# A change to a kernel

A Trainium2 kernel in Tile. Each change is traced through the code before it is run; then its result is given, and at the end why.

## The inputs

From the reference program:

~~~python
D_MODEL = 1024
BATCH = 1
SEQ = 512
DEPTH = 1
GM_W = 512
GM_GROUPS = 4
GM_CHUNK = 128
ML_H = 4
ML_DH = 128
ML_W = ML_H * ML_DH
ML_CHUNK = 64
CONV_K = 4
NSA_H = 8
NSA_G = 2
NSA_R = NSA_H // NSA_G
NSA_DH = 64
NSA_W = NSA_H * NSA_DH
NSA_KV = NSA_G * NSA_DH
NSA_NB = 3
CMP_BLOCK = 32
CMP_STRIDE = 16
SEL_BLOCK = 64
TOP_N = 8
WINDOW = 512
NSA_QC = 32
N_BRANCH = 3
D_FF = 4 * D_MODEL
EPS = 1e-6
NEG = -1e30
BIG = 1e4
F32 = jnp.float32
SPLIT_SIZES = (GM_W, GM_W, ML_W, ML_W, ML_W, ML_W, ML_H, ML_H, NSA_W, NSA_KV, NSA_KV, NSA_KV, NSA_KV, NSA_KV, NSA_KV, NSA_H * NSA_NB, D_MODEL, D_MODEL, D_MODEL)
P_TOTAL = sum(SPLIT_SIZES)
kernel_name = 'hybrid_gmlp_mlstm_nsa_block'
_first_inputs = setup_inputs
_narrow_inputs = setup_inputs
~~~

The reference program's inputs, by name, type and shape:

~~~text
x: float32 [1, 512, 1024]
c: float32 [1, 1024]
g_norm1: float32 [1, 1024]
g_norm2: float32 [1, 1024]
w_ada: float32 [1, 1024, 6144]
b_ada: float32 [1, 6144]
w_in: float32 [1, 1024, 7456]
gm_ln_g: float32 [1, 512]
gm_ln_b: float32 [1, 512]
gm_ws: float32 [1, 4, 128, 128]
gm_bs: float32 [1, 4, 128]
ml_conv_w: float32 [1, 4, 1024]
ml_conv_b: float32 [1, 1024]
ml_gate_b: float32 [1, 8]
ml_norm_g: float32 [1, 512]
nsa_pe_k: float32 [1, 32, 64]
nsa_pe_v: float32 [1, 32, 64]
nsa_phi_k1: float32 [1, 2048, 64]
nsa_phi_k2: float32 [1, 64, 64]
nsa_phi_v1: float32 [1, 2048, 64]
nsa_phi_v2: float32 [1, 64, 64]
w_up_a: float32 [1, 512, 1024]
w_up_b: float32 [1, 512, 1024]
w_up_c: float32 [1, 512, 1024]
w_out: float32 [1, 1024, 1024]
w_mlp1: float32 [1, 1024, 4096]
w_mlp2: float32 [1, 4096, 1024]
g_final: float32 [1024]
~~~

## The kernel

This version passes the check below. Parts that the changes do not touch are left out, as marked.

~~~python
from contextlib import ExitStack
import concourse.bass as bass
import concourse.tile as tile
from concourse import mybir
from concourse.masks import make_identity
from concourse._compat import with_exitstack
F32 = mybir.dt.float32
F32R = mybir.dt.float32r
AF = mybir.ActivationFunctionType
ALU = mybir.AluOpType
AX = mybir.AxisListType
P = 128
S = 512
D = 1024
KD = D // P
NT = S // P
FF = 4096
NF = FF // P
EPS = 1e-6
NEG = -1e33
GELU_C = 0.7978845608028654
GELU_A = 0.044715
ML_SCALE = 128.0 ** -0.5
FILL_AT = (2,3,4,4)
DVE_HI = True
SB_BUFS = 3
PRE_FILL = 16
SPLIT_SB = (0,1)
SLOPES = [2.0 ** (-(h + 1)) for h in range(8)]
V_C, V_G1, V_G2, V_SH1, V_SC1, V_SH2, V_SC2, V_CB, V_CW, V_PEK, V_PEV, V_LNG, V_LNB, V_NG, V_N = (
    0, 8, 16, 24, 32, 40, 48, 56, 64, 96, 128, 160, 164, 168, 172)
R_GB, R_BS = 0, 8
ZT_NKC, ZT_NVC, ZT_GU, ZT_MQK, ZT_SIG = 0, 1, 2, 6, 14
def boff(tb):
    return tb * (tb + 1) // 2 * P
def doff(sb):
    return [0, 512, 896, 1152][sb]
@with_exitstack
def trunk_kernel(ctx: ExitStack, tc: tile.TileContext, x, vecs, rows, late_rows, ada1, w_ada,
                 w_early, w_zt, w_tok, w_small, phi1, phi2, ws_t, w_up, w_out, w_m1, w_m2, out):
    nc = tc.nc
    V, A, G, T = nc.vector, nc.scalar, nc.gpsimd, nc.tensor
    const = ctx.enter_context(tc.tile_pool(name="const", bufs=1))
    stream = ctx.enter_context(tc.tile_pool(name="stream", bufs=2))
    small = ctx.enter_context(tc.tile_pool(name="small", bufs=2))
    psum = ctx.enter_context(tc.tile_pool(name="psum", bufs=2, space=bass.MemoryType.PSUM))
    work = ctx.enter_context(tc.tile_pool(name="work", bufs=1))
    nsa_scope, first_scope, win_scope, gm_scope, ml_scope = [ExitStack() for _ in range(5)]
    nsa = nsa_scope.enter_context(tc.tile_pool(name="nsa", bufs=1, reuse_waits="tile"))
    first = first_scope.enter_context(tc.tile_pool(name="first", bufs=1, reuse_waits="tile"))
    SLOTS = {"h": 16, "yc": 8, "kv": 20, "mr": 8}
    def page(tag, name, dt=F32, width=S):
        t = work.tile([P, 520 if tag == "kv" else S], dt, name=name, tag=tag, bufs=SLOTS[tag])
        return t[:, :width]
    def temp(pool, name, tag, bufs, dt=F32, width=S):
        return pool.tile([P, width], dt, name=name, tag=tag, bufs=bufs)
    def bank(tag, name):
        return psum.tile([P, 512], F32, name=name, tag=tag)
    def f(ap):
        return ap.bitcast(F32)
    def split(hi, lo, src, scale=None):
        if scale is None:
            A.copy(hi, src)
            V.tensor_tensor(lo, src, f(hi), op=ALU.subtract)
        else:
            A.activation(hi, src, AF.Copy, scale=scale)
            V.scalar_tensor_tensor(lo, src, scale, f(hi), op0=ALU.mult, op1=ALU.subtract)
    def load(src, cols):
        raw = stream.tile([P, D], F32, name="w_raw", tag="raw", bufs=3)
        nc.sync.dma_start(raw[:, :cols], src)
        return raw[:, :cols]
    def chunk(src, cols=D, pool_lo=False, dve_hi=False):
        raw = load(src, cols)
        hi = stream.tile([P, D], F32R, name="w_hi", tag="hi")[:, :cols]
        lo = stream.tile([P, D], F32R, name="w_lo", tag="lo")[:, :cols]
        V.tensor_copy(hi, raw) if dve_hi else A.copy(hi, raw)
        (G if pool_lo else V).tensor_tensor(lo, raw, f(hi), op=ALU.subtract)
        return hi, lo
    def mm3(ps, ah, al, bh, bl, first, last):
        T.matmul(ps, ah, bh, start=first, stop=False)
        T.matmul(ps, ah, bl, start=False, stop=False)
        T.matmul(ps, al, bh, start=False, stop=last)
    def rstd_of(ss, n, name, scale=1.0 / D):
        r = small.tile([P, n], F32, name=name)
        V.tensor_scalar(r, ss, scale, EPS, op0=ALU.mult, op1=ALU.add)
        G.tensor_tensor(r, r, mhalf[:, 0:r.shape[1]], op=ALU.pow)
        return r
    def tsl(tb):
        return slice(tb * P, (tb + 1) * P)
    vec = const.tile([P, V_N], F32, name="vec")
    nc.sync.dma_start(vec, vecs)
    xt = []
    for tb in range(NT):
        pr = []
        for hf in range(2):
            t = page("kv", "x_in")
            nc.sync.dma_start(t, x[tsl(tb), hf * 512:(hf + 1) * 512])
            pr.append(t)
        xt.append(pr)
    ident = const.tile([P, P], F32, name="ident")
    make_identity(nc, ident)
    mhalf = const.tile([P, 16], F32, name="mhalf")
    G.memset(mhalf, -0.5)
    ones = const.tile([P, P], F32, name="ones")
    V.memset(ones, 1.0)
    cond = const.tile([P, KD], F32, name="cond")
    cth = small.tile([P, KD], F32, name="cth")
    A.activation(cth, vec[:, V_C:V_C + 8], AF.Tanh, scale=0.5)
    V.scalar_tensor_tensor(cth, cth, 1.0, vec[:, V_C:V_C + 8], op0=ALU.add, op1=ALU.mult)
    V.tensor_scalar(cond, cth, 0.5, None, op0=ALU.mult)
    bsc1 = nsa.tile([P, 8], F32, name="bsc1")
    V.tensor_scalar(bsc1, vec[:, V_SC1:V_SC1 + 8], 1.0, None, op0=ALU.add)
    ss1 = small.tile([P, NT, 2], F32, name="ss1")
    xT = [first.tile([P, 4, S], F32, name=f"xT{hf}") for hf in range(2)]
    for tb in range(NT):
        for hf in range(2):
# ... lines 117 to 123 left out
            if hf == 0:
                A.activation(junk, xi, AF.Square, accum_out=ss1[:, tb, 0:1])
                V.tensor_copy(dst, src)
            else:
                V.scalar_tensor_tensor(junk, xi, 1.0, xi, op0=ALU.mult, op1=ALU.mult, accum_out=ss1[:, tb, 1:2])
                A.copy(dst, src)
    ssum = small.tile([P, NT], F32, name="ssum")
    V.tensor_tensor(ssum, ss1[:, :, 0], ss1[:, :, 1], op=ALU.add)
    r1 = rstd_of(ssum, NT, "r1")
    rb = first.tile([P, S], F32, name="rb")
    dg = first.tile([P, S], F32, name="dg")
    for tb in range(NT):
# ... lines 136 to 139 left out
    def early_mod(j):
        raws = []
        for q in range(4):
            raw = temp(first, "ada_raw", "ada", 8)
            nc.sync.dma_start(raw, ada1[j][:, q * 512:(q + 1) * 512])
            raws += [raw[:, 0:256], raw[:, 256:512]]
        ws_early[j] = chunk(w_early[j], 768, pool_lo=True)
        if j == 0:
            accs_[j] = [(w, cond[:, k:k + 1]) for k, w in enumerate(raws)]
            return
        acc = temp(first, "ada_acc", "acc", 2, width=D)
        prod = [acc[:, i * 256:(i + 1) * 256] for i in (1, 2, 3)]
        acc = acc[:, 0:256]
        for k, w in enumerate(raws):
            if k in (3, 5, 7):
                A.activation(prod[(k - 3) // 2], w, AF.Copy, scale=cond[:, k:k + 1])
            elif k == 0:
                V.tensor_scalar(acc, w, cond[:, 0:1], None, op0=ALU.mult)
            else:
                V.scalar_tensor_tensor(acc, w, cond[:, k:k + 1], acc, op0=ALU.mult, op1=ALU.add)
        G.tensor_tensor(prod[0], prod[0], prod[1], op=ALU.add)
        G.tensor_tensor(prod[0], prod[0], prod[2], op=ALU.add)
        V.tensor_tensor(acc, acc, prod[0], op=ALU.add)
        accs_[j] = [(acc, ones[:, 0:1])]
    def early_h(j):
        tp = bank("T", "ada_T")
        ts_ = accs_.pop(j)
        for i, (a, c_) in enumerate(ts_):
            for u in range(2):
                T.matmul(tp[:, u:u + 1], a[:, u * P:(u + 1) * P], c_, start=i == 0 and u == 0,
                         stop=i == len(ts_) - 1 and u == 1)
        if j == 0:
            rp = bank("T", "r_T")
            T.matmul(rp, ones, dg, start=True, stop=True)
            A.copy(rb, rp)
        ab = small.tile([P, 2], F32, name="ab")
# ... lines 176 to 180 left out
        A.activation(hi, h, AF.Identity, bias=ab[:, 1:2])
# ... lines 182 to 184 left out
    with tc.manual_schedule(engines={mybir.EngineType.PE}):
        early_mod(0)
        early_h(0)
        for j in range(KD):
            wh, wl = ws_early.pop(j)
            if j + 1 < KD:
                early_mod(j + 1)
            for i in range(6):
                T.matmul(early[i], wh[:, tsl(i)], hh[j], start=j == 0, stop=False)
            if j + 1 < KD:
                early_h(j + 1)
            for i in range(6):
                T.matmul(early[i], wh[:, tsl(i)], hl[j], start=False, stop=False)
                T.matmul(early[i], wl[:, tsl(i)], hh[j], start=False, stop=j == KD - 1)
    master = nsa.tile([P, 512], F32, name="master")
    G.iota(master, pattern=[[1, 512]], base=-384, channel_multiplier=-1, allow_small_or_imprecise_dtypes=True)
    G.affine_select(out=master, in_=master, pattern=[[-1, 512]], compare_op=ALU.is_ge, fill=NEG, base=384,
                    channel_multiplier=1)
    cmaster = nsa.tile([P, NT, 32], F32, name="cmaster")
    G.iota(cmaster, pattern=[[-128, NT], [16, 32]], base=0, channel_multiplier=-1,
           allow_small_or_imprecise_dtypes=True)
    G.tensor_scalar(cmaster, cmaster, 15.5, None, op0=ALU.add)
    G.affine_select(out=cmaster, in_=cmaster, pattern=[[128, NT], [-16, 32]], compare_op=ALU.is_ge, fill=NEG,
                    base=-31, channel_multiplier=1)
    flag = const.tile([P, 1], F32, name="flag")
    G.memset(flag, 1.0)
    G.affine_select(out=flag, in_=flag, pattern=[[0, 1]], compare_op=ALU.is_ge, fill=0.0, base=-31,
                    channel_multiplier=1)
    dmask = const.tile([P, P], F32, name="dmask")
    G.memset(dmask, 0.0)
    G.affine_select(out=dmask, in_=dmask, pattern=[[1, P]], compare_op=ALU.is_ge, fill=-NEG, base=0,
                    channel_multiplier=-1)
    p2 = nsa.tile([64, 192], F32, name="p2")
    nc.sync.dma_start(p2, phi2)
    gb = nsa.tile([P, 8], F32, name="gb")
    nc.sync.dma_start(gb, rows[R_GB:R_GB + 8].partition_broadcast(P))
    def zt(n, pool_lo=False, tag="mm"):
        wh, wl = chunk(w_zt[n], D, pool_lo)
        ps = bank(tag, "zt")
        for k in range(KD):
            mm3(ps, wh[:, tsl(k)], wl[:, tsl(k)], hh[k], hl[k], k == 0, k == KD - 1)
        return ps
    def ztok(n, evac, pool_lo=True):
        ps = [bank("mm", "ztok") for _ in range(2)]
        for c in range(2):
            wh, wl = chunk(w_tok[n * 2 + c], D, pool_lo)
            for tb in range(NT):
                o = ps[tb // 2][:, (tb % 2) * 256:(tb % 2) * 256 + 256]
                for kk in range(4):
                    k = 4 * c + kk
                    ws_ = slice(kk * 256, (kk + 1) * 256)
                    T.matmul(o, hh[k][:, tsl(tb)], wh[:, ws_], start=k == 0 and tb % 2 == 0, stop=False)
                    T.matmul(o, hl[k][:, tsl(tb)], wh[:, ws_], start=False, stop=False)
                    T.matmul(o, hh[k][:, tsl(tb)], wl[:, ws_], start=False, stop=k == KD - 1 and tb % 2 == 1)
            if c == 0:
                yield 1
        for tb in range(NT):
# ... lines 242 to 251 left out
    def evac_q(h):
        ps = early[h // 2]
        r = (h % 2) * 64
        o = 64 - r
        A.activation(Q2[h][r:r + 64, :], ps[r:r + 64, :], AF.Copy, scale=0.125)
        V.scalar_tensor_tensor(Q2[h][o:o + 64, :], ps[r:r + 64, :], 0.125, f(Q2[h][r:r + 64, :]), op0=ALU.mult,
                               op1=ALU.subtract)
    def evac_k(br, g):
        ps = early[4 + br]
        r = g * 64
        o = 64 - r
        A.copy(Khh[br, g][r:r + 64, :], ps[r:r + 64, :])
        A.copy(Khh[br, g][o:o + 64, :], ps[r:r + 64, :])
        V.tensor_tensor(Kll[br, g][r:r + 64, :], ps[r:r + 64, :], f(Khh[br, g][r:r + 64, :]), op=ALU.subtract)
        V.tensor_copy(Kll[br, g][o:o + 64, :], f(Kll[br, g][r:r + 64, :]))
# ... lines 267 to 272 left out
    kch = nsa.tile([P, 64], F32R, name="kch")
    kcl = nsa.tile([P, 64], F32R, name="kcl")
    wins = {}
    first_scope.close()
    cw = win_scope.enter_context(tc.tile_pool(name="cw", bufs=1, reuse_waits="tile"))
    def windows(n, ps, pe):
        w = temp(cw, "win", "win", 2, width=D).rearrange("p (m g c) -> p m g c", m=16, g=2)
        G.memset(w[:, :, :, 31:32], 0.0)
        for g in range(2):
            r = g * 64
            for p_ in range(2):
                for half in range(2):
                    src = ps[r:r + 64, :].rearrange("d (c m p) -> d p m c", m=8, p=2)[
                        :, p_, :, half:half + 31]
                    pev = vec[r:r + 64, pe:pe + 32].rearrange("d (m p) -> d p m", p=2)[
                        :, p_, half * 8:half * 8 + 8].unsqueeze(2).to_broadcast([64, 8, 31])
                    V.tensor_tensor(w[p_ * 64:p_ * 64 + 64, half * 8:half * 8 + 8, g, 0:31], src, pev, op=ALU.add)
        wins[n] = halves("win_r", w.rearrange("p m g c -> p m (g c)"), V)
    def halves(name, src, eng):
        t = temp(cw, name, name, 2, F32R, width=2 * D).rearrange("p (m s c) -> p m s c", m=16, s=2)
        A.copy(t[:, :, 0, :], src)
        eng.tensor_tensor(t[:, :, 1, :], src, f(t[:, :, 0, :]), op=ALU.subtract)
        return t
    phis = []
    def compress(n):
# ... lines 298 to 301 left out
        hs = small.tile([64, 64], F32, name="c_hid")
        t1 = small.tile([64, 64], F32, name="c_t1")
# ... lines 304 to 306 left out
        V.tensor_tensor(t1, hs, hs, op=ALU.mult)
        V.tensor_scalar(t1, t1, GELU_A, 1.0, op0=ALU.mult, op1=ALU.add)
        V.tensor_tensor(t1, t1, hs, op=ALU.mult)
        A.activation(t1, t1, AF.Tanh, scale=GELU_C)
        V.scalar_tensor_tensor(t1, t1, 1.0, hs, op0=ALU.add, op1=ALU.mult)
        V.tensor_scalar(hs, t1, 0.5, None, op0=ALU.mult)
        if n == 0:
            kp = bank("S", "kcmp")
            T.matmul(kp[:, :64], p2[:, 0:128], hs, start=True, stop=True)
            split(kch, kcl, kp[:, :64])
            return
        for g in range(2):
            hr = small.tile([64, 4, 32], F32, name="c_rep")
# ... lines 320 to 322 left out
            vv = nsa.tile([P, 128], F32R, name=f"vc{g}")
# ... lines 324 to 330 left out
    V32 = [nsa.tile([P, 2, 2, 128], F32, name=f"v32_{tb}") for tb in range(NT)]
    mg = const.tile([P, NT, 8], F32, name="mg")
    gate = const.tile([P, NT, 24], F32, name="gate")
    gv3 = gate.rearrange("p t (h b) -> p t h b", b=3)
    sm = [bank(t, "sm") for t in ("mm", "mm", "acc", "acc")]
    for c, (k0, k1) in enumerate(((0, 3), (3, 6), (6, 8))):
        wh, wl = chunk(w_small[:, k0 * 288:k1 * 288], (k1 - k0) * 288, pool_lo=True)
        for tb in range(NT):
            for k in range(k0, k1):
                ws_ = slice((k - k0) * 288, (k - k0 + 1) * 288)
                T.matmul(sm[tb][:, :288], hh[k][:, tsl(tb)], wh[:, ws_], start=k == 0, stop=False)
                T.matmul(sm[tb][:, :288], hl[k][:, tsl(tb)], wh[:, ws_], start=False, stop=False)
                T.matmul(sm[tb][:, :288], hh[k][:, tsl(tb)], wl[:, ws_], start=False, stop=k == KD - 1)
    for tb in range(NT):
        src = sm[tb][:, 0:256].rearrange("p (b g e) -> p b g e", b=2, g=2)
# ... lines 346 to 348 left out
        V.tensor_tensor(mg[:, tb, :], sm[tb][:, 256:264], gb, op=ALU.add)
        A.activation(gate[:, tb, :], sm[tb][:, 264:288], AF.Tanh, scale=0.5)
    V.tensor_scalar(gate, gate, 1.0, 0.5, op0=ALU.add, op1=ALU.mult)
    V.tensor_scalar(gv3[:, 0, :, 0], gv3[:, 0, :, 0], flag, None, op0=ALU.mult)
# ... lines 353 to 355 left out
    def cmp_scores(g):
# ... lines 357 to 368 left out
        V.tensor_tensor(cs, sp, cb, op=ALU.add)
        yield
        c3 = cs.rearrange("p (n c) -> p n c", c=32)
        cm = small.tile([P, 16], F32, name="cmx")
        V.tensor_reduce(cm, c3, axis=AX.X, op=ALU.max)
        V.tensor_tensor(c3, c3, cm.unsqueeze(2).to_broadcast([P, 16, 32]), op=ALU.subtract)
# ... lines 375 to 377 left out
        V.tensor_reduce(cm, c3, axis=AX.X, op=ALU.add)
        V.reciprocal(cm, cm)
        cg = small.tile([P, 16], F32, name="cgate")
        V.tensor_tensor(cg.rearrange("p (t r) -> p t r", t=4), cm.rearrange("p (t r) -> p t r", t=4),
                        gv3[:, :, g * 4:(g + 1) * 4, 0], op=ALU.mult)
        V.tensor_tensor(c3, c3, cg.unsqueeze(2).to_broadcast([P, 16, 32]), op=ALU.mult)
        yield
        tp = bank("T", "cT")
        for tb in range(NT):
# ... lines 387 to 392 left out
    def scores(n, tb):
        h, br = divmod(n, 2)
        if tb == 0:
# ... lines 396 to 398 left out
            mx = small.tile([P, NT], F32, name="mx", bufs=3)
            sums = small.tile([P, NT], F32, name="sums", bufs=3)
# ... lines 401 to 407 left out
        V.tensor_tensor_reduce(out=sb_[:, boff(tb):boff(tb) + n_], in0=sp[:, :n_], in1=bias_of[h][:, 512 - n_:],
                               scale=1.0, scalar=-3e38, op0=ALU.add, op1=ALU.max, accum_out=mx[:, tb:tb + 1])
        if tb == NT - 1:
            V.tensor_scalar(mx, mx, -1.0, None, op0=ALU.mult)
    def exps(n, tb):
        sb_, mx, sums = step_[n]
        b = sb_[:, boff(tb):boff(tb) + (tb + 1) * P]
        A.activation(b, b, AF.Exp, bias=mx[:, tb:tb + 1], accum_out=sums[:, tb:tb + 1])
    def scale(n, t0, t1):
        h, br = divmod(n, 2)
        sb_, _, sums = step_[n]
        V.reciprocal(sums[:, t0:t1], sums[:, t0:t1])
        V.tensor_tensor(sums[:, t0:t1], sums[:, t0:t1], gv3[:, t0:t1, h, br + 1], op=ALU.mult)
        for tb in range(t0, t1):
            b = sb_[:, boff(tb):boff(tb) + (tb + 1) * P]
            V.tensor_scalar(b, b, sums[:, tb:tb + 1], None, op0=ALU.mult)
    pts_ = {}
    def turn(n, sb):
# ... lines 426 to 428 left out
        for tb in range(sb, NT):
            T.transpose(tp[:, tsl(tb)], sb_[:, boff(tb) + c0:boff(tb) + c0 + P], ident)
        if sb in SPLIT_SB:
            ph, pl = temp(att, "pt_hi", "pt", 8, F32R), temp(att, "pt_lo", "pt", 8, F32R)
            split(ph[:, c0:], pl[:, c0:], tp[:, c0:])
            pts_[n, sb] = (ph, pl)
        else:
            pt = temp(att, "pt", "pt", 8)
            A.copy(pt[:, c0:], tp[:, c0:])
            pts_[n, sb] = (pt,)
    def apply(n, sb):
        h, br = divmod(n, 2)
        g, r = divmod(h, 4)
        if br == 0 and sb == 0:
            pr = slice(r * 32, r * 32 + 32)
            accs[h] = bank("acc", "pv")
            T.matmul(accs[h], vc[g][pr, :], pc[g][0][pr, :], start=True, stop=False)
            T.matmul(accs[h], vc[g][pr, :], pc[g][1][pr, :], start=False, stop=False)
        acc = accs[h]
        c0 = sb * P
        last = br == 1 and sb == NT - 1
        t = pts_.pop((n, sb))
        vv = (V2 if len(t) == 2 else V32)[sb][:, br, g, :]
        for p_ in t:
            T.matmul(acc[:, c0:], vv, p_[:, c0:], start=False, stop=last and p_ is t[-1])
        if not last:
            return
        i = h // 2
        if h % 2 == 0:
# ... lines 458 to 470 left out
    def evac_gv(half):
        def ev(tb, ps):
            if half == 0:
                gvr[tb] = page("mr", "gv")
            A.copy(gvr[tb][:, half * 256:half * 256 + 256], ps)
        return ev
    def gelu2(ts):
        tmp = [temp(gm, "g_tmp", "tmp", 6) for _ in ts]
        for t, u in zip(ts, tmp):
            A.activation(u, t, AF.Square)
        for t, u in zip(ts, tmp):
            V.tensor_scalar(u, u, GELU_A, 1.0, op0=ALU.mult, op1=ALU.add)
        for t, u in zip(ts, tmp):
            V.tensor_tensor(u, u, t, op=ALU.mult)
            A.activation(u, u, AF.Tanh, scale=GELU_C)
        for t, u in zip(ts, tmp):
            V.scalar_tensor_tensor(t, u, 1.0, t, op0=ALU.add, op1=ALU.mult)
    def gmlp():
# ... lines 489 to 492 left out
        st = small.tile([P, NT, 2], F32, name="gst")
        for tb in range(NT):
            s6 = small.tile([P, 6], F32, name="g_s6", bufs=4)
            V.bn_stats(s6, gvr[tb])
            V.bn_aggr(st[:, tb, :], s6)
        rs = rstd_of(st[:, :, 1], NT, "g_rs", scale=0.25)
        V.tensor_scalar(rs, rs, 0.5, None, op0=ALU.mult)
        yield
        vh, vl = [], []
        for tb in range(NT):
# ... lines 503 to 507 left out
        for g in range(4):
# ... lines 509 to 517 left out
            yah[g], yal[g] = page("mr", "ya_hi", F32R), page("mr", "ya_lo", F32R)
            split(yah[g], yal[g], y, scale=0.5)
            yield
    bias_t = const.tile([P, 10, 4], F32, name="d_bias")
    em = const.tile([P, NT, 4], F32, name="em")
    mprow = const.tile([4, S], F32, name="mprow")
    def mlstm_gates():
        lf, e, u, w = [small.tile([P, NT, 4], F32, name=f"lf{i}", bufs=1) for i in range(4)]
        fg = mg[:, :, 4:8]
        V.tensor_scalar(e, fg, -1.0, None, op0=ALU.mult)
        V.tensor_tensor(e, e, fg, op=ALU.min)
        A.activation(e, e, AF.Exp)
        V.tensor_scalar(u, e, 1.0, None, op0=ALU.add)
        V.tensor_scalar(w, u, -1.0, None, op0=ALU.add)
        V.tensor_tensor(w, e, w, op=ALU.subtract)
        V.reciprocal(lf, u)
        V.tensor_tensor(w, w, lf, op=ALU.mult)
        A.activation(u, u, AF.Ln)
        V.tensor_tensor(u, u, w, op=ALU.add)
        V.scalar_tensor_tensor(lf, fg, 0.0, u, op0=ALU.min, op1=ALU.subtract)
        def row(name):
            return temp(gm, name, "row", 4)[:4, :]
        lfr, ir, br = row("lfr"), row("ir"), row("br")
        for dst, src in ((lfr, lf), (ir, mg)):
# ... lines 542 to 545 left out
        for tb in range(NT):
# ... lines 547 to 549 left out
        V.tensor_tensor(mprow, mr, br, op=ALU.subtract)
        yield
        tq = bank("T", "gT2")
        for tb in range(NT):
# ... lines 554 to 556 left out
        V.tensor_tensor(cur, ir, br, op=ALU.subtract)
# ... lines 558 to 567 left out
        V.tensor_copy(bias_t.rearrange("p n h -> p (n h)"), tq[:, :40])
        A.activation(em.rearrange("p t h -> p (t h)"), tq[:, 40:56], AF.Exp, scale=-1.0)
        yield
    mvh = [None] * 4
    mvl = [None] * 4
    og = [None] * 4
    nums = [None] * 4
    den = const.tile([P, NT, 4], F32, name="den")
    qk = {}
    ready = set()
    def evac_mv(half):
        def ev(tb, ps):
            if half == 0:
                mvh[tb] = page("kv", "mv_hi", F32R, 520).rearrange("p (h e) -> p h e", h=4)
                mvl[tb] = page("kv", "mv_lo", F32R)
            hs = slice(2 * half, 2 * half + 2)
            split(mvh[tb][:, hs, 0:128], mvl[tb][:, half * 256:half * 256 + 256].rearrange("p (h e) -> p h e", h=2),
                  ps.rearrange("p (h e) -> p h e", h=2))
            A.copy(mvh[tb][:, hs, 128:130], onez[:, 0:2].unsqueeze(1).to_broadcast([P, 2, 2]))
        return ev
    def evac_og(half):
        def ev(tb, ps):
            if half == 0:
                og[tb] = temp(post, "og", "og", 4)
            o = og[tb][:, half * 256:half * 256 + 256]
            A.activation(o, ps, AF.Tanh, scale=0.5)
        return ev
    def conv(i, ps):
        y = temp(ml_, "conv_y", "cy", 2)
        cw = lambda j: vec[:, V_CW + j * 8 + i:V_CW + j * 8 + i + 1]
        A.activation(y, ps, AF.Identity, scale=cw(3), bias=vec[:, V_CB + i:V_CB + i + 1])
        for d in range(1, 4):
            V.scalar_tensor_tensor(y[:, d:], ps[:, :S - d], cw(3 - d), y[:, d:], op0=ALU.mult, op1=ALU.add)
        th = temp(ml_, "conv_t", "ct", 1)
        A.activation(th, y, AF.Tanh, scale=0.5)
        V.scalar_tensor_tensor(y, th, 1.0, y, op0=ALU.add, op1=ALU.mult)
        if i >= 4:
            V.tensor_scalar(y, y, 0.5, ML_SCALE, op0=ALU.mult, op1=ALU.mult)
        qk[i] = (page("kv", "qk_hi", F32R), page("kv", "qk_lo", F32R))
        split(*qk[i], y, scale=0.5 if i < 4 else None)
    pts = {}
    def head_weights(h):
# ... lines 610 to 616 left out
        for sb in range(NT):
            for tb in range(sb, NT):
                src = md if tb == sb else mp
                o = doff(sb) + (tb - sb) * P
                n = base[tb - sb] + sb
                A.activation(d[:, o:o + P], src[:, tsl(tb)], AF.Exp, scale=-1.0, bias=bias_t[:, n, h:h + 1])
        ph, pl = temp(ml_, "p_hi", "p_hi", 2, F32R, width=1280), temp(ml_, "p_lo", "p_lo", 2, F32R, width=1280)
        (qh, ql), (kh, kl) = qk[h], qk[4 + h]
        for sb in range(NT):
            c0 = sb * P
            sp = bank("S", "S")
            mm3(sp[:, c0:], kh[:, tsl(sb)], kl[:, tsl(sb)], qh[:, c0:], ql[:, c0:], True, True)
            ds = slice(doff(sb), doff(sb) + S - c0)
            V.tensor_tensor(d[:, ds], sp[:, c0:], d[:, ds], op=ALU.mult)
            split(ph[:, ds], pl[:, ds], d[:, ds])
            pts[h, sb] = (ph[:, ds], pl[:, ds], c0)
    def head_values(h):
        for tp_ in range(2):
            ac = bank("acc", "mpv")
            for u in range(2):
                tb = tp_ * 2 + u
                o = ac[:, u * 130:u * 130 + 130]
                for sb in range(tb + 1):
                    ph, pl, c0 = pts[h, sb]
                    ts_ = slice(tb * P - c0, (tb + 1) * P - c0)
                    ph, pl = ph[:, ts_], pl[:, ts_]
                    T.matmul(o, ph, mvh[sb][:, h, :], start=sb == 0, stop=False)
                    T.matmul(o[:, :128], ph, mvl[sb][:, tsl(h)], start=False, stop=False)
                    T.matmul(o, pl, mvh[sb][:, h, :], start=False, stop=sb == tb)
            for u in range(2):
                tb = tp_ * 2 + u
                if nums[tb] is None:
                    nums[tb] = page("kv", "num")
                A.copy(nums[tb][:, tsl(h)], ac[:, u * 130:u * 130 + 128])
# ... lines 651 to 653 left out
    mst = const.tile([P, NT, 4, 2], F32, name="m_st")
    def head_stats(h):
        for tb in range(NT):
            s6 = small.tile([P, 6], F32, name="m_s6", bufs=4)
            V.bn_stats(s6, nums[tb][:, tsl(h)])
            V.bn_aggr(mst[:, tb, h, :], s6)
    def chain(*gens):
        for g_ in gens:
            yield from g_
    def mlstm_out():
        r = small.tile([P, NT, 4], F32, name="m_r", bufs=1)
        v = small.tile([P, NT, 4], F32, name="m_v", bufs=1)
        V.tensor_scalar(r, den, -1.0, None, op0=ALU.mult)
        V.tensor_tensor(r, r, den, op=ALU.max)
        V.tensor_tensor(r, r, em, op=ALU.max)
        V.reciprocal(r, r)
        V.tensor_tensor(v, mst[:, :, :, 1], r, op=ALU.mult)
        V.tensor_tensor(v, v, r, op=ALU.mult)
        V.tensor_scalar(v, v, EPS, None, op0=ALU.add)
        G.tensor_tensor(v.rearrange("p t h -> p (t h)"), v.rearrange("p t h -> p (t h)"), mhalf, op=ALU.pow)
        V.tensor_tensor(r, r, v, op=ALU.mult)
        yield
        for tb in range(NT):
            for h in range(4):
                V.tensor_scalar(nums[tb][:, tsl(h)], nums[tb][:, tsl(h)], mst[:, tb, h, 0:1], r[:, tb, h:h + 1],
                                op0=ALU.subtract, op1=ALU.mult)
            V.scalar_tensor_tensor(nums[tb], og[tb], 1.0, nums[tb], op0=ALU.add, op1=ALU.mult)
        yield
        for i in range(4):
# ... lines 683 to 685 left out
            ybh[i], ybl[i] = page("kv", "yb_hi", F32R), page("kv", "yb_lo", F32R)
            split(ybh[i], ybl[i], tp, scale=ngh[:, i:i + 1])
            if i == 1:
                yield
# ... lines 690 to 692 left out
    def merge(b, yh, yl, pool_lo=True):
        for jp in range(4):
            sig = []
            for u in range(2):
                ps = zt(ZT_SIG + b * 8 + 2 * jp + u, pool_lo)
                s_ = temp(post, "sig", "sig", 2)
                A.activation(s_, ps, AF.Tanh, scale=0.5)
                sig.append(s_)
                yield 1
            wh, wl = chunk(w_up[b][jp], D, pool_lo)
            for u in range(2):
                j = 2 * jp + u
                ps = bank("mm", "up")
                for k in range(4):
                    mm3(ps, wh[:, tsl(u * 4 + k)], wl[:, tsl(u * 4 + k)], yh[k], yl[k], k == 0, k == 3)
                if macc[j] is None:
                    macc[j] = temp(post, "merged", "m", 8)
                    V.scalar_tensor_tensor(macc[j], sig[u], 1.0, ps, op0=ALU.add, op1=ALU.mult)
                else:
                    V.scalar_tensor_tensor(sig[u], sig[u], 1.0, ps, op0=ALU.add, op1=ALU.mult)
                    V.tensor_tensor(macc[j], macc[j], sig[u], op=ALU.add)
                if b == 1:
                    t_ = "yc" if j < 4 else "mr"
                    mh[j], ml[j] = page(t_, "merged_hi", F32R), page(t_, "merged_lo", F32R)
                    split(mh[j], ml[j], macc[j], scale=0.5)
            yield 1
    def early_fill():
        units = [("t", 0), ("t", 1), ("t", 2), ("t", 3)] + [("z", g) for g in range(4)] + [
            ("t", 4), ("t", 5), ("t", 6), ("t", 7)]
        def prep(u):
            return chunk(w_tok[u[1]] if u[0] == "t" else w_zt[ZT_GU + u[1]], D, True, DVE_HI)
        nxt = prep(units[0])
        for m, (kind, i) in enumerate(units):
            wh, wl = nxt
            if m + 1 < len(units):
                nxt = prep(units[m + 1])
            if kind == "z":
                ps = bank("mm", "zt")
                for k in range(KD):
                    mm3(ps, wh[:, tsl(k)], wl[:, tsl(k)], hh[k], hl[k], k == 0, k == KD - 1)
                    if k < KD - 1:
                        yield
# ... lines 735 to 741 left out
            for tb in range(NT):
                o = ps[tb // 2][:, (tb % 2) * 256:(tb % 2) * 256 + 256]
                for kk in range(4):
                    k = 4 * c + kk
                    ws_ = slice(kk * 256, (kk + 1) * 256)
                    T.matmul(o, hh[k][:, tsl(tb)], wh[:, ws_], start=k == 0 and tb % 2 == 0, stop=False)
                    T.matmul(o, hl[k][:, tsl(tb)], wh[:, ws_], start=False, stop=False)
                    T.matmul(o, hh[k][:, tsl(tb)], wl[:, ws_], start=False, stop=k == KD - 1 and tb % 2 == 1)
                    if kk == 1 or (kk == 3 and (c == 0 or tb % 2 == 0)):
                        yield
                if c == 1 and tb % 2 == 1:
                    ev = (evac_gv(0), evac_gv(1), evac_mv(0), evac_mv(1))[n]
                    for t_ in (tb - 1, tb):
                        ev(t_, ps[t_ // 2][:, (t_ % 2) * 256:(t_ % 2) * 256 + 256])
                    yield
    def fill_og():
        for half in range(2):
            yield from ztok(4 + half, evac_og(half))
    def run(gen, n=1):
        for _ in range(n):
            next(gen, None)
    onez = const.tile([P, 2], F32, name="onez")
# ... lines 764 to 771 left out
    att = nsa_scope.enter_context(tc.tile_pool(name="att", bufs=1, reuse_waits="tile"))
    for _ in cmp_scores(0):
        pass
    NS = 16
    cmp1 = cmp_scores(1)
    left = 96 - PRE_FILL
    E_ = mybir.EngineType
    with tc.manual_schedule(engines={E_.PE, E_.Activation, E_.DVE}):
        done = 0
        for n in range(NS + 2):
            for i in range(4):
# ... lines 783 to 788 left out
                k = (n * 4 + FILL_AT[i]) * left // (4 * (NS + 2))
                if n >= 2 and i > 0:
                    turn(n - 2, i)
                if n >= 3 and i == 0:
                    apply(n - 3, 3)
                run(fill, k - done)
                done = k
                if n >= 2 and i == 0:
                    turn(n - 2, i)
                if n >= 2 and i > 0:
                    apply(n - 2, i - 1)
                if 1 <= n <= NS and i >= 2:
                    scale(n - 1, 2 * i - 4, 2 * i - 2)
                if n in (6, 7):
                    run(cmp1)
# ... lines 804 to 807 left out
    post = ctx.enter_context(tc.tile_pool(name="post", bufs=1, reuse_waits="tile"))
    gm = gm_scope.enter_context(tc.tile_pool(name="gm", bufs=1, reuse_waits="tile"))
    ngh = const.tile([P, 4], F32, name="ngh")
    V.tensor_scalar(ngh, vec[:, V_NG:V_NG + 4], 0.5, None, op0=ALU.mult)
    bsr = gm.tile([P, 512], F32, name="bsr")
    nc.sync.dma_start(bsr, rows[R_BS:R_BS + 512].partition_broadcast(P))
    wst = temp(gm, "wst", "tmp", 6)
    nc.sync.dma_start(wst, ws_t)
    G.affine_select(out=wst.rearrange("p (g t) -> p g t", g=4), in_=wst.rearrange("p (g t) -> p g t", g=4),
                    pattern=[[0, 4], [1, P]], compare_op=ALU.is_ge, fill=0.0, base=0, channel_multiplier=-1)
    wsh = gm.tile([P, 512], F32R, name="wsh")
    wsl = gm.tile([P, 512], F32R, name="wsl")
    wp = bank("T", "ws_sum")
    T.matmul(wp, ones, wst, start=True, stop=True)
# ... lines 822 to 830 left out
    ml_ = ml_scope.enter_context(tc.tile_pool(name="ml", bufs=1, reuse_waits="tile"))
# ... lines 832 to 854 left out
    late = ctx.enter_context(tc.tile_pool(name="late", bufs=1, reuse_waits="tile"))
    def ada_acc(piece):
        acc = [late.tile([P, S], F32, name="ada2", tag="ada2", bufs=2) for _ in range(2)]
        for k in range(KD):
# ... lines 859 to 861 left out
            else:
                raw = late.tile([P, D], F32, name="ada_raw", tag="araw", bufs=2)
                nc.sync.dma_start(raw, src)
            for hf in range(2):
                w = raw[:, hf * 512:(hf + 1) * 512]
                if k == 0:
                    V.tensor_scalar(acc[hf], w, cond[:, 0:1], None, op0=ALU.mult)
                else:
                    V.scalar_tensor_tensor(acc[hf], w, cond[:, k:k + 1], acc[hf], op0=ALU.mult, op1=ALU.add)
            if k < KD - 1:
                yield None
        yield acc
    gts_ = {}
    def ada_bcast(piece, row):
        for acc in ada_acc(piece):
            if acc is None:
                yield
        res = []
        for hf in range(2):
            r = page("kv", "ab2") if row > 2 else late.tile([P, S], F32, name="gt", tag="gt", bufs=2)
            nc.sync.dma_start(r, late_rows[row * D + hf * 512:row * D + (hf + 1) * 512].partition_broadcast(P))
            tp = bank("T", "ada_b")
            T.matmul(tp, ones, acc[hf], start=True, stop=True)
            V.tensor_tensor(r, r, tp, op=ALU.add)
            res.append(r)
        gts_[row] = res
        yield
    def modulation():
        yield from ada_bcast(2, 0)
        yield from ada_bcast(3, 3)
        g2 = []
        for hf in range(2):
            g2.append(page("kv", "g2"))
            nc.sync.dma_start(g2[hf], late_rows[5 * D + hf * 512:5 * D + (hf + 1) * 512].partition_broadcast(P))
        yield from ada_bcast(4, 4)
        for r, g in zip(gts_[4], g2):
            V.scalar_tensor_tensor(r, r, 1.0, g, op0=ALU.add, op1=ALU.mult)
    mod = modulation()
    for _ in merge(1, ybh, ybl):
        run(mod, 2)
    for _ in mod:
        pass
    x1 = [[page("h", "x1") for _ in range(2)] for _ in range(NT)]
    for tb in range(NT):
        for hf in range(2):
            nc.sync.dma_start(x1[tb][hf], x[tsl(tb), hf * 512:(hf + 1) * 512])
    def lm(name, dt):
        return temp(post, name, "m", 8, dt)
    def lw(name, dt):
        return temp(late, name, "w", 8, dt)
    def lkv(name, dt):
        return page("kv", name, dt)
    def tok_gemm(chunks, ah, al, finish, tags, held=None, between=None):
        ps = [bank(t, "tok") for t in tags]
        n = len(chunks)
        nh = len(held) // 4 if held else 0
        def step(tb, k, wh, wl):
            T.matmul(ps[tb], ah[k][:, tsl(tb)], wh, start=k == 0, stop=False)
            T.matmul(ps[tb], al[k][:, tsl(tb)], wh, start=False, stop=False)
            T.matmul(ps[tb], ah[k][:, tsl(tb)], wl, start=False, stop=k == 2 * n - 1)
        for c in range(n - nh):
            wh, wl = chunk(chunks[c])
            for tb in range(NT):
                for kk in range(2):
                    ws_ = slice(kk * 512, (kk + 1) * 512)
                    step(tb, 2 * c + kk, wh[:, ws_], wl[:, ws_])
        wk = {}
        for c in range(n - nh, n):
            raw = load(chunks[c], D)
            for kk in range(2):
                wh, wl = [held.pop(0)(n_, F32R) for n_ in ("wk_hi", "wk_lo")]
                split(wh, wl, raw[:, kk * 512:(kk + 1) * 512])
                wk[2 * c + kk] = (wh, wl)
        for tb in range(NT):
            for k in sorted(wk):
                if between is not None:
                    between(tb, k)
                step(tb, k, *wk[k])
            finish(tb, ps[tb])
    def add_out(hf, gt, ss=None, then=None):
        def fin(tb, ps):
            t = temp(post, "o_tmp", "sig", 2)
            V.tensor_tensor(t, ps, gt[hf], op=ALU.mult)
            V.tensor_tensor(x1[tb][hf], x1[tb][hf], t, op=ALU.add)
            if ss is not None:
                A.activation(t, x1[tb][hf], AF.Square, accum_out=ss[:, tb, hf:hf + 1])
            if then is not None:
                then(tb)
        return fin
    ss2 = small.tile([P, NT, 2], F32, name="ss2")
    hh2 = [page("kv", "h2_hi", F32R) for _ in range(KD)]
    hl2 = [page("kv", "h2_lo", F32R) for _ in range(KD)]
    def rstd_block(ss, tb, name):
        s_ = small.tile([P, 1], F32, name=name + "s", bufs=4)
        V.tensor_tensor(s_, ss[:, tb, 0:1], ss[:, tb, 1:2], op=ALU.add)
        r = small.tile([P, 1], F32, name=name, bufs=4)
        V.tensor_scalar(r, s_, 1.0 / D, EPS, op0=ALU.mult, op1=ALU.add)
        G.tensor_tensor(r, r, mhalf[:, 0:r.shape[1]], op=ALU.pow)
        return r
    xa = [None] * NT
    hs = {}
    def scaled(tb):
        xa[tb] = page("h", "x1_g2")
        G.tensor_tensor(xa[tb], x1[tb][0], gts_[4][0], op=ALU.mult)
    def norm2(tb):
        t1 = temp(post, "xn", "og", 4)
        V.tensor_tensor(t1, x1[tb][1], gts_[4][1], op=ALU.mult)
        r = rstd_block(ss2, tb, "r2")
        for hf, t in enumerate((xa[tb], t1)):
            V.scalar_tensor_tensor(t, t, r, gts_[3][hf], op0=ALU.mult, op1=ALU.add)
            hs[tb, hf] = t
    def norm2_t(tb):
        for hf in range(2):
            tp = bank("T", "x_T")
            for q in range(4):
                T.transpose(tp[:, tsl(q)], hs[tb, hf][:, tsl(q)], ident)
            h = temp(late, "h_tmp", "ht", 2)
            A.copy(h, tp)
            for q in range(4):
                j = hf * 4 + q
                split(hh2[j][:, tsl(tb)], hl2[j][:, tsl(tb)], h[:, tsl(q)])
    gt1 = gts_[0]
    tok_gemm([w_out[c] for c in range(4)], mh, ml, add_out(0, gt1, ss2, scaled), ("mm", "mm", "S", "S"))
    first_m1 = []
    def m1_half(half):
        cs = slice(half * 256, half * 256 + 256)
        for n in range(2):
            if half == 0:
                first_m1.append((*chunk(w_m1[n]), bank("S", "m1")))
            wh, wl, ps = first_m1[n]
            for k in range(KD):
                mm3(ps[:, cs], wh[:, tsl(k)], wl[:, tsl(k)], hh2[k][:, cs], hl2[k][:, cs],
                    half == 0 and k == 0, half == 1 and k == KD - 1)
    def woven(tb, k):
        if (tb, k) in X_AT:
            norm2_t(X_AT.index((tb, k)))
    X_AT = ((2, 4), (3, 1))
    with tc.manual_schedule(engines={mybir.EngineType.PE}):
        tok_gemm([w_out[4 + c] for c in range(4)], mh, ml, add_out(1, gt1, ss2, norm2), ("acc", "acc", "mm", "mm"),
                 [lm] * 8 + [lw] * 8, woven)
        norm2_t(2)
        m1_half(0)
        norm2_t(3)
        m1_half(1)
    ss3 = small.tile([P, NT, 2], F32, name="ss3")
    gfin = [page("h", "gfin") for _ in range(2)]
    for hf in range(2):
        nc.sync.dma_start(gfin[hf], late_rows[2 * D + hf * 512:2 * D + (hf + 1) * 512].partition_broadcast(P))
    mod = ada_bcast(5, 1)
    def final(tb):
        r = rstd_block(ss3, tb, "r3")
        for hf in range(2):
            V.scalar_tensor_tensor(x1[tb][hf], x1[tb][hf], r, gfin[hf], op0=ALU.mult, op1=ALU.mult)
            nc.sync.dma_start(out[tsl(tb), hf * 512:(hf + 1) * 512], x1[tb][hf])
    def relu2(n, ps):
        mk = (lm, lw, lambda n_, d_: page("yc", n_, d_), lambda n_, d_: page("mr", n_, d_))[n // 4]
        a, b = mk("f_hi", F32R), mk("f_lo", F32R)
        t = temp(post, "relu", "og", 4)
        A.activation(t, ps, AF.Relu)
        V.tensor_tensor(t, t, t, op=ALU.mult)
        split(a, b, t)
        fh.append(a)
        fl.append(b)
    for part in range(2):
        fh, fl = [], []
        for n in range(NF // 2):
            if part == 0 and n < 2:
                ps = first_m1[n][2]
            else:
                wh, wl = chunk(w_m1[part * (NF // 2) + n])
                ps = bank(("mm", "S")[n % 2], "m1")
                for k in range(KD):
                    mm3(ps, wh[:, tsl(k)], wl[:, tsl(k)], hh2[k], hl2[k], k == 0, k == KD - 1)
            relu2(n, ps)
            if n > 2:
                next(mod, None)
        gt2 = gts_[1]
        for hf in range(2):
            base = (part * 2 + hf) * 8
            last = part == 1 and hf == 1
            tok_gemm([w_m2[base + c] for c in range(8)], fh, fl,
                     add_out(hf, gt2, ss3 if part else None, final if last else None),
                     ("acc", "acc", "T", "T") if hf == 0 else ("mm", "mm", "S", "S"),
                     [lkv] * 16 if last else None)
def _layout(inp):
    import numpy as np
    i = {k: np.ascontiguousarray(np.asarray(v)) for k, v in inp.items()}
    def cols(v):
        return v.reshape(-1, P).T
    def tiles_t(w):
        k, n = w.shape
        return w.reshape(k // P, P, n // P, P).transpose(2, 1, 0, 3).reshape(n // P, P, k)
    def tiles_k(w):
        k, n = w.shape
        return w.reshape(k // 256, 2, P, n // 512, 512).transpose(3, 0, 2, 1, 4).reshape(-1, P, 1024)
    b = i["b_ada"][0].reshape(6, D)
    pe = [np.concatenate([i[n][0].T] * 2, axis=0) for n in ("nsa_pe_k", "nsa_pe_v")]
    vecs = np.concatenate([
        cols(i["c"][0]), cols(i["g_norm1"][0]), cols(i["g_norm2"][0]), cols(b[0]), cols(b[1]), cols(b[3]), cols(b[4]),
        cols(i["ml_conv_b"][0]), *[cols(i["ml_conv_w"][0, j]) for j in range(4)], *pe,
        cols(i["gm_ln_g"][0]), cols(i["gm_ln_b"][0]), cols(i["ml_norm_g"][0])], axis=1)
    rows = np.concatenate([i["ml_gate_b"][0], i["gm_bs"][0].reshape(-1)])
    late = np.concatenate([b[2], b[5], i["g_final"], b[3], b[4], i["g_norm2"][0]])
    wa = i["w_ada"][0]
    ada1 = wa[:, :2 * D].reshape(KD, P, 2, KD, P).transpose(3, 1, 0, 2, 4).reshape(KD, P, 2 * D)
    w = i["w_in"][0]
    o = {}
    at = 0
    for n, s in (("gu", 512), ("gv", 512), ("mq", 512), ("mk", 512), ("mv", 512), ("mo", 512), ("mi", 4), ("mf", 4),
                 ("nq", 512), ("nkc", 128), ("nvc", 128), ("nks", 128), ("nvs", 128), ("nkw", 128), ("nvw", 128),
                 ("ng", 24), ("ga", 1024), ("gb", 1024), ("gc", 1024)):
        o[n] = w[:, at:at + s]
        at += s
    w_early = np.concatenate([o["nq"], o["nks"], o["nkw"]], axis=1).reshape(KD, P, 768)
    w_zt = tiles_t(np.concatenate([o["nkc"], o["nvc"], o["gu"], o["mq"], o["mk"], o["ga"], o["gb"], o["gc"]], axis=1))
    w_tok = np.concatenate([o["gv"], o["mv"], o["mo"]], axis=1)
    w_tok = w_tok.reshape(2, 4, P, 6, 256).transpose(3, 0, 2, 1, 4).reshape(12, P, D)
    w_small = np.concatenate([o["nvs"], o["nvw"], o["mi"], o["mf"], o["ng"]], axis=1)
    w_small = w_small.reshape(KD, P, 288).transpose(1, 0, 2).reshape(P, KD * 288)
    phi1 = np.stack([i[n][0].reshape(16, P, 64).transpose(1, 0, 2).reshape(P, D)
                     for n in ("nsa_phi_k1", "nsa_phi_v1")])
    phi2 = np.concatenate([i["nsa_phi_k2"][0], i["nsa_phi_k2"][0], i["nsa_phi_v2"][0]], axis=1)
    ws_t = i["gm_ws"][0].transpose(2, 0, 1).reshape(P, 512)
    ups = np.stack([i[n][0].reshape(4, P, 4, 2, P).transpose(2, 1, 3, 0, 4).reshape(4, P, D)
                    for n in ("w_up_a", "w_up_b", "w_up_c")])
    m2 = i["w_mlp2"][0]
    w_m2 = np.concatenate([tiles_k(m2[:FF // 2]), tiles_k(m2[FF // 2:])])
    return {
        "x": i["x"][0], "vecs": vecs, "rows": rows, "late_rows": late, "ada1": ada1, "w_ada": wa,
        "w_early": w_early, "w_zt": w_zt, "w_tok": w_tok, "w_small": w_small, "phi1": phi1, "phi2": phi2,
        "ws_t": ws_t, "w_up": ups, "w_out": tiles_k(i["w_out"][0]), "w_m1": tiles_t(i["w_mlp1"][0]), "w_m2": w_m2,
    }
def kernel(**inputs):
# ... lines 1095 to 1100 left out
    for name, a in packed.items():
        a = np.ascontiguousarray(a)
        arrays[f"in_{name}"] = a
        args.append(nc.dram_tensor(f"in_{name}", a.shape, mybir.dt.from_np(a.dtype), kind="ExternalInput").ap())
    args.append(nc.dram_tensor("out_0", (S, D), F32, kind="ExternalOutput").ap())
    with tile.TileContext(nc, schedule_with_timeline_sim=True) as tc:
        trunk_kernel(tc, *args)
    r = run_bass_kernel_spmd(nc, [arrays], core_ids=[0])
    return r.results[0]["out_0"].reshape(1, S, D)
~~~

## The check

Each version is built for the chip and then run in the instruction-level simulator with its race detector on. The run must end, and the outputs must be finite and agree with the reference within bounds. A version can fail by a data race, a semaphore race, a deadlock, NaN or inf, wrong values, a read of memory that it has not written, or a refusal by the build. The simulator fills memory that was never written with NaN and refuses most reads of bytes that still belong to an earlier tile. Tile gives a tile its slot at its first write; tiles of one tag take their slots in the order in which the code first writes them, while other ready work may be reordered; a deadlock over slots is found when the kernel is built.

## Change 1, to the kernel above

~~~diff
--- before.py
+++ after.py
@@ -911,14 +911,24 @@
         return temp(late, name, "w", 8, dt)
     def lkv(name, dt):
         return page("kv", name, dt)
-    def tok_gemm(chunks, ah, al, finish, tags, held=None, between=None):
+    def tok_gemm(chunks, ah, al, finish, tags, held=None, between=None, tail=None):
         ps = [bank(t, "tok") for t in tags]
+        pt = bank(tail[0], "tok") if tail is not None else None
         n = len(chunks)
         nh = len(held) // 4 if held else 0
+        def mm3t(p_, ah_, al_, wh, wl, k):
+            T.matmul(p_, ah_, wh, start=k == 0, stop=False)
+            T.matmul(p_, al_, wh, start=False, stop=False)
+            T.matmul(p_, ah_, wl, start=False, stop=k == 2 * n - 1)
         def step(tb, k, wh, wl):
-            T.matmul(ps[tb], ah[k][:, tsl(tb)], wh, start=k == 0, stop=False)
-            T.matmul(ps[tb], al[k][:, tsl(tb)], wh, start=False, stop=False)
-            T.matmul(ps[tb], ah[k][:, tsl(tb)], wl, start=False, stop=k == 2 * n - 1)
+            if tail is not None and tb == NT - 1 and k < 2 * (n - nh):
+                half_step(0, k, wh, wl)
+                half_step(1, k, wh, wl)
+                return
+            mm3t(ps[tb], ah[k][:, tsl(tb)], al[k][:, tsl(tb)], wh, wl, k)
+        def half_step(u, k, wh, wl):
+            us = slice(u * 256, u * 256 + 256)
+            mm3t((ps[-1], pt)[u][:, us], ah[k][:, tsl(NT - 1)], al[k][:, tsl(NT - 1)], wh[:, us], wl[:, us], k)
         for c in range(n - nh):
             wh, wl = chunk(chunks[c])
             for tb in range(NT):
@@ -933,6 +943,12 @@
                 split(wh, wl, raw[:, kk * 512:(kk + 1) * 512])
                 wk[2 * c + kk] = (wh, wl)
         for tb in range(NT):
+            if tail is not None and tb == NT - 1:
+                for u in range(2):
+                    for k in sorted(wk):
+                        half_step(u, k, *wk[k])
+                    tail[1]((ps[tb], pt)[u], u, slice(u * 256, u * 256 + 256))
+                continue
             for k in sorted(wk):
                 if between is not None:
                     between(tb, k)
@@ -1013,6 +1029,32 @@
         for hf in range(2):
             V.scalar_tensor_tensor(x1[tb][hf], x1[tb][hf], r, gfin[hf], op0=ALU.mult, op1=ALU.mult)
             nc.sync.dma_start(out[tsl(tb), hf * 512:(hf + 1) * 512], x1[tb][hf])
+    sst = small.tile([P, 2], F32, name="sst")
+    xg = {}
+    def final_half(ps, u, us):
+        tb = NT - 1
+        if u == 0:
+            xg[0] = temp(post, "o_g", "og", 4)
+            G.tensor_tensor(xg[0], x1[tb][0], gfin[0], op=ALU.mult)
+            xg[1] = temp(post, "o_g", "og", 4)
+        t = temp(post, "o_tmp", "sig", 2)
+        xs = x1[tb][1][:, us]
+        V.tensor_tensor(t[:, us], ps[:, us], gts_[1][1][:, us], op=ALU.mult)
+        V.tensor_tensor(xs, xs, t[:, us], op=ALU.add)
+        A.activation(t[:, us], xs, AF.Square, accum_out=sst[:, u:u + 1])
+        if u == 0:
+            V.tensor_tensor(ss3[:, tb, 0:1], ss3[:, tb, 0:1], sst[:, 0:1], op=ALU.add)
+            G.tensor_tensor(xg[1][:, us], xs, gfin[1][:, us], op=ALU.mult)
+            return
+        V.tensor_tensor(ss3[:, tb, 1:2], ss3[:, tb, 0:1], sst[:, 1:2], op=ALU.add)
+        r = small.tile([P, 1], F32, name="r4")
+        V.tensor_scalar(r, ss3[:, tb, 1:2], 1.0 / D, EPS, op0=ALU.mult, op1=ALU.add)
+        V.tensor_tensor(xg[1][:, us], xs, gfin[1][:, us], op=ALU.mult)
+        G.tensor_tensor(r, r, mhalf[:, 0:1], op=ALU.pow)
+        A.activation(xg[0], xg[0], AF.Copy, scale=r)
+        nc.sync.dma_start(out[tsl(tb), 0:512], xg[0])
+        V.tensor_scalar(xg[1], xg[1], r, None, op0=ALU.mult)
+        nc.sync.dma_start(out[tsl(tb), 512:D], xg[1])
     def relu2(n, ps):
         mk = (lm, lw, lambda n_, d_: page("yc", n_, d_), lambda n_, d_: page("mr", n_, d_))[n // 4]
         a, b = mk("f_hi", F32R), mk("f_lo", F32R)
@@ -1042,7 +1084,7 @@
             tok_gemm([w_m2[base + c] for c in range(8)], fh, fl,
                      add_out(hf, gt2, ss3 if part else None, final if last else None),
                      ("acc", "acc", "T", "T") if hf == 0 else ("mm", "mm", "S", "S"),
-                     [lkv] * 16 if last else None)
+                     [lkv] * 16 if last else None, tail=("T", final_half) if last else None)
 def _layout(inp):
     import numpy as np
     i = {k: np.ascontiguousarray(np.asarray(v)) for k, v in inp.items()}
~~~

### Trace

1. The hunks in order.
   - `tok_gemm` gains `tail`. `pt = bank(tail[0], "tok")` takes a PSUM tile of tag `T`. `mm3t` holds the three old matmuls. `step` sends token block 3 to `half_step` when a tail exists and `k < 2 * (n - nh)`. `half_step` uses columns 0:256 of `ps[-1]` or 256:512 of `pt`.
   - The last loop: for `tb == NT - 1` with a tail, two passes over the held weights, each followed by `tail[1](...)`, then `continue`.
   - New `sst` [P,2] in `small`, dict `xg`, and `final_half`, which uses tags `og` (4), `sig` (2), new `r4` in `small`, and engines V, A, G and sync DMA.
   - The last call passes `tail=("T", final_half)` only when `last`.

2. Calls without a tail. `tail=None` leaves `pt = None`, and `step` falls to `mm3t(ps[tb], ah[k][:, tsl(tb)], ...)` with the same flags `start=k == 0` and `stop=k == 2 * n - 1`. The two w_out calls and three of the four w_m2 calls are therefore unchanged. `half_step` is defined after `step`, but before `step` is first called.

3. Loop numbers in the tail call. `chunks` has 8 entries, so n = 8; `held` has 16, so nh = 4. Chunks c = 0..3 give k = 0..7, all below 2*(8-4) = 8, so block 3 always goes to `half_step` there.
   - First trip, c=0, kk=0, tb=3: u=0 writes `ps[3][:, 0:256]` with start, u=1 writes `pt[:, 256:512]` with start.
   - Middle trip, c=2, kk=1: k=5, both halves accumulate.
   - Held part: k = 8..15. Blocks 0..2 call `step` with k >= 8 and tb < 3, which goes to `mm3t`. Block 3 runs u=0 over k=8..15 and stops at 15, then u=1 likewise.
   
   Each half receives all 16 k and three products each. `fh` and `fl` hold 16 tiles of the part, so `ah[15]` exists. `wh` is 512 wide, so `wh[:, 256:512]` is in range.

4. Does a start clear another group's bits? The Trainium skill's PSUM page says that `first_mm` clears the bits of the whole bank on the quadrants written. Here half 0 lies in the second `S` bank and half 1 in a `T` bank, each with one open group, so neither clears the other. Unwritten columns of `ps[3]` and `pt` must not be read: `final_half` reads `ps[:, us]` with u=0 from `ps[tb]` at 0:256 and u=1 from `pt` at 256:512, exactly the written columns.

5. Is there a bank for `pt`? The pool has tags `mm`, `S`, `acc`, `T`, each with 2 buffers of one bank: 8 banks. No bank is added. The previous call (part 1, hf 0) uses `("acc", "acc", "T", "T")`; its `ps[2]` and `ps[3]` hold both `T` slots. The first write of `pt` waits until the older of these is released, which happens after `add_out` reads it in `V.tensor_tensor(t, ps, gt[hf], op=ALU.mult)`. Those readers need only the previous call's matmuls, `gt2`, `x1` and a `sig` slot, none of which waits on the tail call. The `ada_b` users of `T` ended in part 0: `mod` needs 8 nexts (7 for None, one for the result) and n = 3..15 gives 13. No cycle forms.

6. Could VectorE read a half while TensorE writes? After u=0 stops, V reads the `S` bank while PE writes the `T` bank for u=1. These are different banks, so the collision rule on the PSUM page is not touched. The read of `pt` follows its k=15 matmul as a tracked dependency.

7. Held weights. The 16 `kv` pages of `lkv` are now read by block 3 twice instead of once. They are released after the last read, and nothing later writes tag `kv`. This costs no slot and blocks nobody.

8. Slots of `og`. `xg[0]` and `xg[1]` are first written in `G.tensor_tensor(xg[0], ...)` and then `G.tensor_tensor(xg[1][:, us], ...)`, in code order. The tag's last four earlier tiles are `relu` ones, whose last readers are in `split(a, b, t)` of part 1; `final` does not use `og`. Two of four slots are taken and stay to the end, and no later request exists.

9. Slots of `sig`. `final_half` takes one `o_tmp` per half, after those of blocks 0..2. The first write is `V.tensor_tensor(t[:, us], ps[:, us], ...)`; the following add and the Square both use `[:, us]`. Is the other half of `t` read? No line does so.

10. Who writes `ss3[:, 3, 0:1]`? Part 1, hf 0 passes `ss3` and writes `accum_out=ss[:, tb, hf:hf + 1]` with hf=0 for tb=3. Column `[:, 3, 1:2]` has no such writer now, since `finish(3)` is skipped. `final_half` writes it itself: `V.tensor_tensor(ss3[:, tb, 1:2], ss3[:, tb, 0:1], sst[:, 1:2], ...)`. The sum is S0 + sst0 in column 0 and S0 + sst0 + sst1 in column 1. Then r = (sum/1024 + EPS)^-0.5, what `rstd_block` gives. `sst` columns are each written by their own Square before being read.

11. Output values. `xg[0] = x1[3][0] * gfin[0]`: is `x1[3][0]` final? Its last write is in part 1, hf 0, earlier in code, and the read waits for it. `xs` gains `ps * gts_[1][1]`, the same as `gt[hf]` with hf=1. `xg[1][:, 0:256]` is made by G and `[:, 256:512]` by V, both after the respective `xs` add, so the whole tile is written before `V.tensor_scalar(xg[1], xg[1], r, ...)`. Multiplying by gfin and then r gives `x1 * r * gfin` up to rounding. The two DMAs cover columns 0:512 and 512:1024 of rows 384:512; `final` still covers blocks 0..2. Every output element is written once.

12. Operand legality. All G operands (`x1`, `gfin`, `xg`, `r`, `mhalf`) are SBUF, so the rule that GpSimd cannot touch PSUM holds. `G.tensor_tensor(r, r, mhalf[:, 0:1], op=ALU.pow)` has the form in `rstd_block`. `A.activation(xg[0], xg[0], AF.Copy, scale=r)` takes a [P,1] pointer scale; the Trainium skill's ScalarE page allows a per-partition scale operand, and `early_mod` uses `scale=cond[:, k:k + 1]` with Copy. `r` is a whole tile rather than a slice, as is `flag` in `V.tensor_scalar(..., flag, None, ...)`, and tiles take `.bitcast` and `.rearrange` like access patterns. All tiles are F32, so no low-precision accumulation arises.

13. Neighbours. V's add on `ss3` waits for A's accumulator; V's `tensor_scalar` to `r`, G's pow, and A's and V's reads of `r` form a chain across engines over one tile. All lie outside critical sections, so the dependency tracking inserts the waits. Tile also handles the same-engine VectorE read-after-write.

14. Space. `sst` and `r4` add a few bytes in two buffers each; the total cannot be formed from the printed lines. The left-out bodies are not touched by the diff.

15. Weighing. No fault was reached on the printed code. The riskiest new access is the `T` bank `pt` opened beside four other accumulation tiles. It is closed by `("acc", "acc", "T", "T")` being evacuated by `add_out` in the call before, and by `(ps[tb], pt)[u]` matching the columns written. The remaining doubt is an unseen limit of the builder, so a pass is forecast.

Verdict before the run: it passes the check (chance of passing: 88 in 100).

### Result

The version passed the check.

## Why change 1 passed

A near version read memory that it had not written, or went out of bounds:

~~~text
RuntimeError: Attempt to read data for psum tensor tok_8485 (id: 359) accessed memory that's potentially conflicting with
  - tok_7919 (line 58, id: 353)
~~~

From that version to this one:

~~~diff
--- before.py
+++ after.py
@@ -914,4 +914,5 @@
     def tok_gemm(chunks, ah, al, finish, tags, held=None, between=None, tail=None):
         ps = [bank(t, "tok") for t in tags]
+        pt = bank(tail[0], "tok") if tail is not None else None
         n = len(chunks)
         nh = len(held) // 4 if held else 0
@@ -921,5 +922,12 @@
             T.matmul(p_, ah_, wl, start=False, stop=k == 2 * n - 1)
         def step(tb, k, wh, wl):
+            if tail is not None and tb == NT - 1 and k < 2 * (n - nh):
+                half_step(0, k, wh, wl)
+                half_step(1, k, wh, wl)
+                return
             mm3t(ps[tb], ah[k][:, tsl(tb)], al[k][:, tsl(tb)], wh, wl, k)
+        def half_step(u, k, wh, wl):
+            us = slice(u * 256, u * 256 + 256)
+            mm3t((ps[-1], pt)[u][:, us], ah[k][:, tsl(NT - 1)], al[k][:, tsl(NT - 1)], wh[:, us], wl[:, us], k)
         for c in range(n - nh):
             wh, wl = chunk(chunks[c])
@@ -938,10 +946,7 @@
             if tail is not None and tb == NT - 1:
                 for u in range(2):
-                    us = slice(u * 256, u * 256 + 256)
-                    pu = ps[tb] if u == 0 else bank(tail[0], "tok")
                     for k in sorted(wk):
-                        wh, wl = wk[k]
-                        mm3t(pu[:, us], ah[k][:, tsl(tb)], al[k][:, tsl(tb)], wh[:, us], wl[:, us], k)
-                    tail[1](pu, u, us)
+                        half_step(u, k, *wk[k])
+                    tail[1]((ps[tb], pt)[u], u, slice(u * 256, u * 256 + 256))
                 continue
             for k in sorted(wk):
~~~

The easiest place to break is the second half of token block 3. Its columns 256:512 accumulate in `pt`, a different tile from `ps[-1]`, so all sixteen k must reach `pt`, beginning with the one that carries `start=k == 0`. `if tail is not None and tb == NT - 1 and k < 2 * (n - nh):` sends k = 0..7 to `half_step(1, k, wh, wl)`, and the held loop adds k = 8..15.

In the near version k = 0..7 of block 3 went full width into `ps[tb]` through `mm3t`. A fresh `bank(tail[0], "tok")` then received only k = 8..15, where `start=k == 0` is never true. `tok_8485` is likely that tile, and `tok_7919` likely the earlier `tok` tile of the call with `("acc", "acc", "T", "T")`. The message names both tiles but not the instruction; likely it is the first matmul without start, accumulating onto the old tile's words.

The rule is in the Trainium skill's PSUM page: a matmul without `first_mm` adds where the bit is set. Without the check, the second half would also lack k = 0..7; its values were not run.

`final_half` then reads `ps[:, us]` only in the columns each tile was given.

On a chip. No chip run of this version is shown, and a pass in the simulator leaves that open.

The trace in hindsight. The deciding step is 3: it runs k = 0..7 and 8..15 by hand and finds that "Each half receives all 16 k", with a start on `pt[:, 256:512]`. Step 4 adds that the two starts lie in different banks and that only written columns are read. Recounting gives n = 8, nh = 4, eight calls of next needed by `mod` and 13 offered, as stated. The pass settles the slot wait for `pt` in step 5, the `og` and `sig` slots of steps 8 and 9, and the builder doubt in step 15. Step 14 left the space total unformed, and the build accepted it.

To carry over. When one PSUM accumulation is split over two tiles, count for each tile that every k reaches it, the one with `start` first, including the k that run in an earlier loop.
